# A change to a kernel

A Trainium2 kernel in raw Bass. Each change is traced through the code before it is run; then its result is given, and at the end why.

## The inputs

From the reference program:

~~~python
D_MODEL = 1024
BATCH = 1
SEQ = 256
DEPTH = 2
N_A_LAYERS = (DEPTH + 1) // 2
N_B_LAYERS = DEPTH // 2
N_DENSE = (DEPTH + 1) // 2
N_MOE = DEPTH // 2
MLA_HEADS = 8
QK_NOPE = 128
QK_ROPE = 64
V_HEAD = 128
Q_LORA = 384
KV_LORA = 256
ROPE_THETA = 10000.0
Q_BLOCK = 128
SWA_HEADS = 16
SWA_KV_HEADS = 2
SWA_HEAD_DIM = 64
WINDOW = 128
BLOCK = 128
REL_BUCKETS = 32
REL_MAX_DIST = 128
D_FF = 2816
N_EXPERTS = 8
TOP_K = 2
D_FF_EXPERT = 3584
EPS = 1e-6
NEG_INF = -1e30
kernel_name = "yoco_mla_swa_sink_t5_moe_trunk"
_drawn_inputs = setup_inputs
def setup_inputs(seed: int = 0) -> dict:
    key = jax.random.key(seed)
    ks = iter(jax.random.split(key, 40))
    f32 = jnp.float32
    def w(shape, fan_in):
        return jax.random.normal(next(ks), shape, f32) * (fan_in ** -0.5)
    def gain(shape):
        return 1.0 + 0.1 * jax.random.normal(next(ks), shape, f32)
    def small(shape, s=0.02):
        return s * jax.random.normal(next(ks), shape, f32)
    x = jax.random.normal(next(ks), (BATCH, SEQ, D_MODEL), f32)
    offset = jax.random.randint(next(ks), (BATCH, 1), 0, 1024, dtype=jnp.int32)
    positions = (offset + jnp.arange(SEQ, dtype=jnp.int32)[None, :]).astype(jnp.int32)
    kvw = SWA_KV_HEADS * SWA_HEAD_DIM
    return {
        "x": x,
        "positions": positions,
        "mla_w_in": w((N_A_LAYERS, D_MODEL, Q_LORA + KV_LORA + QK_ROPE), D_MODEL),
        "mla_g_q": gain((N_A_LAYERS, Q_LORA)),
        "mla_g_kv": gain((N_A_LAYERS, KV_LORA)),
        "mla_w_uq": w((N_A_LAYERS, Q_LORA, MLA_HEADS * (QK_NOPE + QK_ROPE)), Q_LORA),
        "mla_w_ukv": w((N_A_LAYERS, KV_LORA, MLA_HEADS * (QK_NOPE + V_HEAD)), KV_LORA),
        "mla_w_o": w((N_A_LAYERS, MLA_HEADS * V_HEAD, D_MODEL), MLA_HEADS * V_HEAD),
        "kv_g": gain((D_MODEL,)),
        "kv_w": w((D_MODEL, 2 * kvw), D_MODEL),
        "kv_b": small((2 * kvw,)),
        "swa_w_q": w((N_B_LAYERS, D_MODEL, SWA_HEADS * SWA_HEAD_DIM), D_MODEL),
        "swa_b_q": small((N_B_LAYERS, SWA_HEADS * SWA_HEAD_DIM)),
        "swa_sinks": small((N_B_LAYERS, SWA_HEADS), 0.5),
        "swa_w_o": w((N_B_LAYERS, SWA_HEADS * SWA_HEAD_DIM, D_MODEL), SWA_HEADS * SWA_HEAD_DIM),
        "swa_b_o": small((N_B_LAYERS, D_MODEL)),
        "rel_bias": small((REL_BUCKETS, SWA_HEADS), 0.5),
        "g_attn": gain((DEPTH, D_MODEL)),
        "g_ffn": gain((DEPTH, D_MODEL)),
        "ffn_w_gate": w((N_DENSE, D_MODEL, D_FF), D_MODEL),
        "ffn_w_up": w((N_DENSE, D_MODEL, D_FF), D_MODEL),
        "ffn_w_down": w((N_DENSE, D_FF, D_MODEL), D_FF),
        "moe_w_router": w((N_MOE, D_MODEL, N_EXPERTS), D_MODEL),
        "moe_w_gate": w((N_MOE, N_EXPERTS, D_MODEL, D_FF_EXPERT), D_MODEL),
        "moe_w_up": w((N_MOE, N_EXPERTS, D_MODEL, D_FF_EXPERT), D_MODEL),
        "moe_w_down": w((N_MOE, N_EXPERTS, D_FF_EXPERT, D_MODEL), D_FF_EXPERT),
        "g_final": gain((D_MODEL,)),
    }
def setup_inputs(seed=0):
    import zlib
    import numpy as np
    out = dict(_drawn_inputs(seed))
    spreads = {}
    factors = {'swa_b_q': 5.837, 'swa_sinks': 7.107}
    for name, (base, spread) in spreads.items():
        noise = np.random.default_rng([zlib.crc32(name.encode()), seed]).standard_normal(out[name].shape)
        drawn = base * np.exp(spread * noise) if base else spread * noise
        out[name] = __import__('jax').numpy.asarray(drawn.astype(out[name].dtype))
    for name, factor in factors.items():
        out[name] = (out[name] * factor).astype(out[name].dtype)
    return out
~~~

## The kernel

This version passes the check below. Parts that the changes do not touch are left out, as marked.

~~~python
from contextlib import ExitStack
import numpy as np
import concourse.bass as bass
from concourse import mybir
ALU = mybir.AluOpType
# ... lines 6 to 11 stand in the diff
D = 1024
KD = D // P
S = 256
TT = S // P
# ... lines 16 to 21 left out
AH, KVH, HD = 16, 2, 64
G = AH // KVH
# ... lines 24 to 26 left out
DFF = 2816
FC = 512
FCH = (DFF + FC - 1) // FC
# ... lines 30 to 37 stand in the diff
RING = 7
SLOT = 4096
C_ID, C_TRI, C_ONE, C_MLA, C_WIN, C_IOTA = 0, 128, 256, 384, 768, 1024
C_E8 = C_IOTA + SLOTS
# ... lines 42 to 44 left out
C_N = C_MH + TT
V_GA0, V_GF0, V_GA1, V_KVG, V_GQ, V_GKV, V_KVB, V_BQ = 0, 8, 16, 24, 32, 35, 37, 38
V_N = V_BQ + G
# ... lines 48 to 73 left out
class Semaphores:
    def __init__(self, sem):
# ... lines 76 to 90 left out
        self.act_chain = sem("act_chain")
# ... lines 92 to 98 left out
        self.xT_mm = sem("xT_mm")
        self.xT_ready = sem("xT_ready")
# ... lines 101 to 129 left out
        self.h_attn0 = sem("h_attn0")
        self.fgu_mm = sem("fgu_mm")
# ... lines 132 to 138 stand in the diff
        self.onehot_ready = sem("onehot_ready")
        self.bias_mm = sem("bias_mm")
# ... lines 141 to 165 left out
        self.counts_ready = sem("counts_ready")
# ... lines 167 to 172 stand in the diff
        self.y_ready_a = sem("y_ready_a")
        self.y_ready_v = sem("y_ready_v")
        self.y_last = sem("y_last")
# ... lines 176 to 184 left out
def build(nc, x, positions, w_in, g_q, g_kv, w_uq, w_ukv, w_o, kv_g, kv_w, kv_b, swa_w_q, swa_b_q,
# ... lines 186 to 193 stand in the diff
        ring = sb("ring", [P, RING, SLOT])
        h = sb("h", [P, TT, D])
        xn = sb("xn", [P, TT, D])
        xT = sb("xT", [P, KD, S])
        xT2 = sb("xT2", [P, KD, S])
        arena = sb("arena", [P, 12288])
        cst = sb("cst", [P, C_N])
        vecs = sb("vecs", [V_N, P])
        vecT = sb("vecT", [P, V_N])
# ... lines 203 to 211 left out
        slots = sb("slots", [P, TT, ITEMS_MAX + 1])
# ... lines 213 to 215 left out
        ident = cst[:, C_ID:C_ID + P]
        def gcol(base, k):
            return vecT[:, base + k:base + k + 1]
        used = [0]
        def carve(n, pattern=None, **dims):
            v = arena[:, used[0]:used[0] + n]
            used[0] += n
            return v.rearrange(pattern, **dims) if pattern else v
# ... lines 224 to 234 left out
        cosn = carve(TT * 2 * HALF, "p (t n) -> p t n", t=TT)
        ang = carve(6 * TT * HALF, "p (a t n) -> p a t n", a=6, t=TT)
        rtmp = carve(2 * MH * HALF, "p (a n) -> p a n", a=2)
        mstat = carve(MH * 8, "p (k n) -> p k n", k=MH)
# ... lines 239 to 251 stand in the diff
        posk = sb("posk", [P, 64])
        tabs_h = sb("tabs_h", [P, 2, 64])
        tabs = sb("tabs", [P, 64])
        used[0] = 0
        Q_BANK = (0, 5, 5, 5)
        sqT = carve(G * S, "p (k n) -> p k n", k=G)
# ... lines 258 to 265 stand in the diff
        used[0] = 0
        sel = carve(TT * SLOTS, "p (t n) -> p t n", t=TT)
        selg = carve(TT * SLOTS, "p (t n) -> p t n", t=TT)
        sgt = carve(TT * P, "p (t n) -> p t n", t=TT)
        xgT = carve(KD * SLOTS, "p (k n) -> p k n", k=KD)
        hh = carve(2 * FC, "p (a n) -> p a n", a=2)
        sg = carve(2 * FC, "p (a n) -> p a n", a=2)
        upl = carve(2 * FC, "p (a n) -> p a n", a=2)
        hhT = carve(2 * 4 * SLOTS, "p (a j n) -> p a j n", a=2, j=4)
        ysb = carve(D)
        grow = carve(D)
# ... lines 277 to 290 stand in the diff
        stream = [
            ("win_q", win[:, :, 0:QL], KD, QL, s.latq_mm, 2),
            ("win_kv", win[:, :, QL:QL + KVL + ROPE], KD, KVL + ROPE, s.latkv_mm, 2),
# ... lines 294 to 296 left out
            ("wo0", wo[:, :, 0:512], KD, 512, s.wo_mm, 4),
            ("wo1", wo[:, :, 512:1024], KD, 512, s.wo_mm, 4),
# ... lines 299 to 317 stand in the diff
            ("wq1", swq[:, 4:8, :], 4, D, s.sq_mm, 4),
            ("swo0", swo[:, :, 0:512], KD, 512, s.swo_mm, 4),
# ... lines 320 to 337 stand in the diff
        pieces += [("d", ECH - 2), ("d", ECH - 1)]
# ... lines 339 to 355 stand in the diff
            for t, landed in enumerate((s.x_loaded0, s.x_loaded1)):
                sp.dma_start(h[:, t, :], x[0, t * P:(t + 1) * P, :]).then_inc(landed, 16)
# ... lines 358 to 369 left out
            sp.dma_start(cst[:], consts).then_inc(s.consts_loaded, 16)
# ... lines 371 to 386 stand in the diff
                    else:
                        k0, c0 = pieces[m - RING]
                        sp.wait_ge(s.down_mm if k0 == "d" else s.gu_mm, i * ECH + (c0 + 2))
                    if kind == "d":
# ... lines 391 to 397 stand in the diff
            sp.wait_ge(s.counts_ready, 1)
            items = sp.value_load(n_items[0:1, 0:1], min_val=NE, max_val=ITEMS_MAX)
# ... lines 400 to 407 left out
        def _(pool):
# ... lines 409 to 450 left out
        def _(act):
# ... lines 452 to 477 left out
            for n in range(4):
                t, half = n // 2, n % 2
                act.wait_ge(s.ukv_v_mm, n + 1)
                act.copy(v_rows[:, t, half * 512:(half + 1) * 512], ps[:, n, :]).then_inc(s.v_ready, 1)
            for i in range(MH + 1):
# ... lines 483 to 489 left out
                if i >= 1:
                    act.wait_ge(s.pT_mm, i)
# ... lines 492 to 516 stand in the diff
            for t in range(TT):
                act.wait_ge(s.sv_mm, t + 1)
                act.copy(sv[:, t, :], ps[:, 7 if t == 0 else 5, 0:P]).then_inc(s.sv_ready, 1)
# ... lines 520 to 561 left out
            def silu_and_last(i, c, narrow):
                a = c % 2
                act.wait_ge(s.gu_mm, i * ECH + (c + 2))
                act.wait_ge(s.hh_ready, i * (2 * ECH) + (2 * max(c - 1, 0) + 1))
                if narrow:
                    act.activation(sg[0:NARROW, a, :], ps[0:NARROW, 2 * a, :], ACT.Silu).then_inc(s.sg_ready, 1)
# ... lines 568 to 576 stand in the diff
                m = NARROW if narrow else SLOTS
                act.copy(hhT[:, c % 2, :, 0:m], ps[:, 4, 0:4 * SLOTS].rearrange("p (j n) -> p j n", j=4)[:, :, 0:m]).then_inc(s.hhT_ready, 1)
            act.sem_inc(s.sg_ready, 1)
# ... lines 580 to 586 left out
            def act_item(i, narrow):
# ... lines 588 to 595 left out
                act.copy(xgT[:, 4:8, :].rearrange("p k n -> p (k n)"), ps[:, 3, 0:4 * SLOTS]).then_inc(s.xgT_ready_a, 1)
                hhT_evac(i, ECH - 1, narrow)
                act.wait_ge(s.down_mm, i * ECH + (ECH + 1))
# ... lines 599 to 606 stand in the diff
                with act.If(many > 0):
# ... lines 608 to 619 left out
        def _(pe):
# ... lines 621 to 744 left out
            out_product("wo", oT, 0, 1, s.wo_mm)
# ... lines 746 to 787 stand in the diff
                else:
                    pe.wait_ge(s.bias_ready, 2 * r)
                for j in range(2):
                    pe.matmul(ps[:, 7, j * 64:(j + 1) * 64], onehot[:, r % 2, j, P:S], tabs[:], start=True, stop=True)
# ... lines 792 to 819 stand in the diff
                if t == 1:
                    rows_to_T(2, 1, 0)
                pe.wait_ge(s.xT_ready, 10 + 4 * t)
# ... lines 823 to 914 left out
            def gather():
                for k in range(KD):
                    for t in range(TT):
# ... lines 918 to 934 stand in the diff
                piece_here(pe, i, "u", c)
# ... lines 936 to 938 left out
                if c != 1:
                    pe.wait_ge(s.hh_ready, i * (2 * ECH) + (2 * max(c - 1, 0) + 1))
                wg, wu = piece("g", c), piece("u", c)
                for k in range(KD):
                    if narrow:
                        lhs = xgT[:, k, 0:NARROW]
# ... lines 945 to 951 stand in the diff
                if j == 0:
                    pe.wait_ge(s.y_ready_a, i + 1)
                    pe.wait_ge(s.y_ready_v, i + 1)
# ... lines 955 to 969 left out
            def down(i, c, narrow):
# ... lines 971 to 976 left out
                for j in range(4):
                    if narrow:
                        lhs = hhT[:, c % 2, j, 0:NARROW]
                        first, last = c == 0 and j == 0, c == ECH - 1 and j == 3
# ... lines 981 to 988 stand in the diff
            pe.wait_ge(s.sel_ready, 3)
# ... lines 990 to 1018 left out
        def _(dve):
# ... lines 1020 to 1038 left out
            def evac_xT(n, t, off, dst, gain):
                dve.wait_ge(s.xT_mm, 2 * n + t + 1)
                for b in range(2):
                    src = ps[:, off + 2 * t + b, :].rearrange("p (k n) -> p k n", k=4)
                    o = dst[:, 4 * b:4 * b + 4, t * P:(t + 1) * P]
                    if gain is None:
                        dve.tensor_copy(o, src).then_inc(s.xT_ready, 1)
                    else:
                        g = vecT[:, gain + 4 * b:gain + 4 * b + 4].unsqueeze(2).to_broadcast([P, 4, P])
                        dve.tensor_tensor(o, src, g, ALU.mult).then_inc(s.xT_ready, 1)
# ... lines 1049 to 1143 left out
            dve.tensor_tensor(tabs[:].rearrange("p (k g v) -> p k v g", k=4, v=KVH), by_h[0], by_h[1], ALU.subtract).then_inc(s.delta_ready, 1)
            link(dve.tensor_copy(sinks[:].rearrange("p (g v) -> p v g", v=KVH), sinks_h[:].rearrange("p (v g) -> p v g", v=KVH)))
            def add_out(n, mm, done):
                t, half = n // 2, n % 2
# ... lines 1148 to 1161 stand in the diff
                for j in range(2):
                    dve.tensor_scalar(onehot[:, r % 2, j, :], posq[:], posk[:, 2 * r + j:2 * r + j + 1], None, ALU.is_ge).then_inc(s.onehot_ready, 1)
            def bias_out(r):
                dve.wait_ge(s.bias_mm, r + 1)
                for dst, c0, nk, m in ((bias1, 0, 4, C_WIN), (bias0, 128, 2, C_WIN + P)):
                    src = ps[:, 7, c0:c0 + nk * 32].rearrange("p (j k h) -> p j k h", j=2, k=nk)
# ... lines 1168 to 1208 stand in the diff
            def swa_scores(q):
# ... lines 1210 to 1302 left out
            def add_rows(i, j):
                t, half = j // 2, j % 2
# ... lines 1305 to 1307 left out
            def dve_item(i, narrow):
# ... lines 1309 to 1312 left out
                for t in range(TT):
                    dve.tensor_scalar(sel[:, t, :], iota, slots[:, t, bass.ds(i + 1, 1)], None, ALU.is_equal).then_inc(s.sel_ready, 1)
                for c in range(ECH):
                    a = c % 2
                    dve.wait_ge(s.sg_ready, i * (4 * ECH) + (4 * c + 5))
                    dve.wait_ge(s.tr_mm, i * ECH + (max(c - 1, 0) + 1))
# ... lines 1319 to 1326 stand in the diff
                dve.tensor_copy(xgT[:, 0:4, :].rearrange("p k n -> p (k n)"), ps[:, 2, 0:4 * SLOTS]).then_inc(s.xgT_ready_v, 1)
                dve.wait_ge(s.down_mm, i * ECH + (ECH + 1))
# ... lines 1329 to 1336 stand in the diff
                    dve_item(i, False)
# ... lines 1338 to 1346 left out
def kernel(**inputs):
# ... lines 1348 to 1351 left out
    for name in _INS:
        a = np.ascontiguousarray(inputs[name])
        arrays["in_" + name] = a
        args.append(nc.dram_tensor("in_" + name, a.shape, mybir.dt.from_np(a.dtype), kind="ExternalInput").ap())
    arrays["consts"] = constants()
    args.append(nc.dram_tensor("consts", (P, C_N), F32, kind="ExternalInput").ap())
    args.append(nc.dram_tensor("out_0", (1, S, D), F32, kind="ExternalOutput").ap())
# ... lines 1359 to 1361 left out
~~~

## The check

Each version is built for the chip and then run in the instruction-level simulator with its race detector on. The run must end, and the outputs must be finite and agree with the reference within bounds. A version can fail by a data race, a semaphore race, a deadlock, NaN or inf, wrong values, a read of memory that it has not written, or a refusal by the build. The simulator fills memory that was never written with NaN and refuses most reads of bytes that still belong to an earlier tile.

## Change 1, to the kernel above

~~~diff
--- before.py
+++ after.py
@@ -6,6 +6,7 @@
 ACT = mybir.ActivationFunctionType
 AX = mybir.AxisListType
 F32 = mybir.dt.float32
+F32R = mybir.dt.float32r
 I32 = mybir.dt.int32
 U32 = mybir.dt.uint32
 P = 128
@@ -30,8 +31,8 @@
 NE, DFE = 8, 3584
 ECH = DFE // FC
 SLOTS = 96
-SG_N = SLOTS // 32
 NARROW = 64
+REST = SLOTS - NARROW
 SWEEPS = -(-S // SLOTS)
 ITEMS_MAX = NE * SWEEPS
 LASTQ = 256
@@ -132,7 +133,12 @@
         self.fsg_ready = sem("fsg_ready")
         self.fhh_ready = sem("fhh_ready")
         self.ftr_mm = sem("ftr_mm")
-        self.fhhT_ready = sem("fhhT_ready")
+        self.fhhT_hi_ready = sem("fhhT_hi_ready")
+        self.fhhT_lo_ready = sem("fhhT_lo_ready")
+        self.whi_ready = sem("whi_ready")
+        self.wlo_ready = sem("wlo_ready")
+        self.xg_ready = sem("xg_ready")
+        self.xhi_ready = sem("xhi_ready")
         self.fdown_mm = sem("fdown_mm")
         self.fh_added = sem("fh_added")
         self.delta_ready = sem("delta_ready")
@@ -167,6 +173,7 @@
         self.gu_mm = sem("gu_mm")
         self.sg_ready = sem("sg_ready")
         self.hh_ready = sem("hh_ready")
+        self.hh_first = sem("hh_first")
         self.tr_mm = sem("tr_mm")
         self.hhT_ready = sem("hhT_ready")
         self.down_mm = sem("down_mm")
@@ -186,8 +193,13 @@
           swa_sinks, swa_w_o, swa_b_o, rel_bias, g_attn, g_ffn, f_gate, f_up, f_down, w_router,
           e_gate, e_up, e_down, g_final, consts, out):
     with ExitStack() as ctx:
+        at = {}
         def sb(name, shape, dt=F32):
-            return ctx.enter_context(nc.sbuf_tensor(name, shape, dt))
+            t = ctx.enter_context(nc.sbuf_tensor(name, shape, dt))
+            at[name] = nc.sbuf_base - 4 * int(np.prod(shape[1:]))
+            return t
+        def over(name, shape, under, columns):
+            return nc.alloc_sbuf_tensor_at(name, shape, F32R, offset=at[under] + 4 * columns)
         ps = ctx.enter_context(nc.psum_tensor("ps", [P, 8, 512], F32))
         s = Semaphores(lambda name: ctx.enter_context(nc.semaphore(name)))
         slot_landed = [s.slot0, s.slot1, s.slot2, s.slot3, s.slot4, s.slot5, s.slot6]
@@ -239,13 +251,20 @@
         kT = xn[:].rearrange("p t n -> p (t n)").rearrange("p (k n) -> p k n", k=MH)
         v_rows = xT[:].rearrange("p k n -> p (k n)").rearrange("p (t n) -> p t n", t=TT)
         oT = xT2
-        used[0] = 0
-        fhhT = carve(2 * 4 * S, "p (a j n) -> p a j n", a=2, j=4)
+        used[0] = 2 * 6 * S
+        fhhT_hi = over("fhhT_hi", [P, 6, S], "arena", 0)
+        fhhT_lo = over("fhhT_lo", [P, 6, S], "arena", 6 * S)
+        xT_hi = over("xT_hi", [P, KD, S], "xT", 0)
+        xT_lo = over("xT_lo", [P, KD, S], "xT2", 0)
+        w_hi = over("w_hi", [P, 2, SLOT // 2], "ring", 5 * SLOT)
+        w_lo = over("w_lo", [P, 2, SLOT // 2], "ring", 6 * SLOT)
         fhh = carve(2 * FC, "p (a n) -> p a n", a=2)
         fsg = carve(2 * FC, "p (a n) -> p a n", a=2)
+        BIAS0 = used[0]
         bias0 = carve(AH * P, "p (k n) -> p k n", k=AH)
         bias1 = carve(AH * S, "p (k n) -> p k n", k=AH)
         onehot = carve(2 * 2 * S, "p (a j n) -> p a j n", a=2, j=2)
+        assert used[0] <= 12288
         posq_i = sb("posq_i", [P, S], I32)
         posq = sb("posq", [P, S])
         posk_i = sb("posk_i", [P, 64], I32)
@@ -258,8 +277,8 @@
         skT = carve(S)
         sv = carve(TT * P, "p (t n) -> p t n", t=TT)
         spT = carve(2 * 3 * P, "p (k n) -> p k n", k=2)
-        assert used[0] <= 4096
-        used[0] = 4096 + AH * 3 * P
+        assert used[0] <= BIAS0
+        used[0] = BIAS0 + AH * 3 * P
         sstat = carve(8 * 2 * AH, "p (a b n) -> p a b n", a=8, b=2)
         soT = xT2
         bo_row = xn[:, 0, :]
@@ -277,14 +296,8 @@
         gfin = carve(D)
         assert used[0] <= 12288
         BIAS_ROUNDS = S // 8
-        def bias_rounds(u):
-            return range(min(4 * max(u - 1, 0), BIAS_ROUNDS), min(4 * u, BIAS_ROUNDS))
         def rows_of(w):
             return w.rearrange("(k p) n -> p k n", p=P)
-        def slot_view(n, k):
-            sl = (n + RING_OFF) % RING
-            return lambda cols: ring[:, sl, 0:k * cols].rearrange("p (k n) -> p k n", k=k)
-        RING_OFF = 5
         win, wuq, wukv, wo = (rows_of(w[0]) for w in (w_in, w_uq, w_ukv, w_o))
         fg, fu, fd = (rows_of(w[0]) for w in (f_gate, f_up, f_down))
         kvw, swq, swo = rows_of(kv_w), rows_of(swa_w_q[0]), rows_of(swa_w_o[0])
@@ -299,19 +312,46 @@
         ]
         def f_cols(c):
             return min(FC, DFF - c * FC)
-        def ffn_gu(c):
-            n = f_cols(c)
-            return [("fg%d" % c, fg[:, :, c * FC:c * FC + n], KD, n, s.fgu_mm, 2 * c + 2),
-                    ("fu%d" % c, fu[:, :, c * FC:c * FC + n], KD, n, s.fgu_mm, 2 * c + 2)]
-        downs = [(c, t, half) for c in range(FCH - 2) for t in range(TT) for half in range(2)]
-        downs += [(c, t, half) for t in range(TT) for c in (FCH - 2, FCH - 1) for half in range(2)]
-        def ffn_d(c):
-            last = max(n for n, d in enumerate(downs) if d[0] == c)
-            return [("fd%d" % c, fd[:, 4 * c:4 * c + f_cols(c) // P, :], f_cols(c) // P, D, s.fdown_mm, last + 1)]
-        stream += ffn_gu(0)
-        for c in range(1, FCH):
-            stream += ffn_gu(c) + ffn_d(c - 1)
-        stream += ffn_d(FCH - 1)
+        units = []
+        for c in range(FCH):
+            nk = SLOT // 2 // f_cols(c)
+            for kind in "gu":
+                units += [(kind, c, k0, nk, f_cols(c)) for k0 in range(0, KD, nk)]
+            if c >= 1:
+                units += [("d", c - 1, half, f_cols(c - 1) // P, 512) for half in range(2)]
+        units.append(("d", FCH - 1, 0, f_cols(FCH - 1) // P, D))
+        NU = len(units)
+        def units_of(kind, c):
+            return [q for q, u in enumerate(units) if u[0] == kind and u[1] == c]
+        downs = [(c, t, half, units_of("d", c)[half]) for c in range(FCH - 1) for half in range(2) for t in range(TT)]
+        downs += [(FCH - 1, t, half, NU - 1) for t in range(TT) for half in range(2)]
+        def used_up(q):
+            if units[q][0] == "d":
+                return s.fdown_mm, 1 + max(n for n, d in enumerate(downs) if d[3] == q)
+            return s.fgu_mm, sum(1 for u in units[:q + 1] if u[0] != "d")
+        rows_T_after = {(0, 0): units_of("g", 1)[0], (0, 1): units_of("g", 1)[1]}
+        for c in range(1, FCH - 1):
+            rows_T_after[(c, 0)] = units_of("d", c - 1)[1]
+            rows_T_after[(c, 1)] = units_of("g", c + 1)[0]
+        for t in range(TT):
+            rows_T_after[(FCH - 1, t)] = units_of("d", FCH - 2)[0]
+        def rows_T_of(q):
+            return [ct for ct in rows_T_after if rows_T_after[ct] == q]
+        BIAS_UNIT0 = 1
+        assert BIAS_UNIT0 + BIAS_ROUNDS <= NU
+        def bias_round_of(q):
+            return q - BIAS_UNIT0 if 0 <= q - BIAS_UNIT0 < BIAS_ROUNDS else None
+        def ffn_piece(kind, c):
+            name, n, last = "f%s%d" % (kind, c), f_cols(c), units_of(kind, c)[-1]
+            if kind == "d":
+                return (name, fd[:, 4 * c:4 * c + n // P, :], n // P, D, s.wlo_ready, last + 1)
+            return (name, (fg if kind == "g" else fu)[:, :, c * FC:c * FC + n], KD, n, s.wlo_ready, last + 1)
+        FFN0 = len(stream)
+        for c in range(FCH):
+            stream += [ffn_piece("g", c), ffn_piece("u", c)]
+            if c >= 1:
+                stream.append(ffn_piece("d", c - 1))
+        stream.append(ffn_piece("d", FCH - 1))
         stream += [
             ("kvw", kvw, KD, 256, s.sv_mm, 2),
             ("wq0", swq[:, 0:4, :], 4, D, s.sq_mm, 4),
@@ -320,18 +360,25 @@
             ("swo1", swo[:, :, 512:1024], KD, 512, s.swo_mm, 4),
         ]
         DENSE = len(stream)
-        assert (DENSE + RING_OFF) % RING == 0
         where = {t[0]: n for n, t in enumerate(stream)}
-        def fills(n):
-            v = n + RING_OFF
-            return v // RING + (1 if v % RING >= RING_OFF else 0)
+        slot_of = [5, 6] + [n % 5 for n in range(DENSE - 2)]
+        fill_of = [sum(1 for m in range(n + 1) if slot_of[m] == slot_of[n]) for n in range(DENSE)]
+        expert_slots = [5, 6] + [slot_of[n] for n in range(DENSE - 5, DENSE)]
+        assert sorted(expert_slots) == list(range(RING))
+        def earlier_fill(n, slot):
+            return max([m for m in range(n) if slot_of[m] == slot], default=None)
         def w_of(name):
             n = where[name]
             _, _, k, cols, _, _ = stream[n]
-            return slot_view(n, k)(cols)
+            return ring[:, slot_of[n], 0:k * cols].rearrange("p (k n) -> p k n", k=k)
         def weights_here(eng, name):
             n = where[name]
-            eng.wait_ge(slot_landed[(n + RING_OFF) % RING], 16 * fills(n))
+            eng.wait_ge(slot_landed[slot_of[n]], 16 * fill_of[n])
+        def unit_of_weights(q):
+            kind, c, k0, nk, cols = units[q]
+            w = w_of("f%s%d" % (kind, c))
+            w = w[:, :, k0 * cols:(k0 + 1) * cols] if kind == "d" else w[:, k0:k0 + nk, :]
+            return [w] + [v[:, q % 2, 0:nk * cols].rearrange("p (k n) -> p k n", k=nk) for v in (w_hi, w_lo)]
         pieces = [("g", 0), ("u", 0), ("g", 1), ("u", 1)]
         for c in range(2, ECH):
             pieces += [("g", c), ("u", c), ("d", c - 2)]
@@ -339,17 +386,29 @@
         NP = len(pieces)
         assert NP % RING == 0
         ppos = {p_: m for m, p_ in enumerate(pieces)}
-        base_fill = (DENSE + RING_OFF) // RING
+        dense_fills = [slot_of.count(sl) for sl in range(RING)]
         def piece_here(eng, i, kind, c):
             m = ppos[(kind, c)]
-            extra = 1 if m % RING >= RING_OFF else 0
-            eng.wait_ge(slot_landed[m % RING], i * (16 * NP // RING) + 16 * (base_fill + m // RING + extra))
+            sl = expert_slots[m % RING]
+            eng.wait_ge(slot_landed[sl], i * (16 * NP // RING) + 16 * (dense_fills[sl] + m // RING + 1))
         def piece(kind, c):
-            sl = ppos[(kind, c)] % RING
+            sl = expert_slots[ppos[(kind, c)] % RING]
             return ring[:, sl, :].rearrange("p (k n) -> p k n", k=4 if kind == "d" else KD)
         eg = e_gate[0].rearrange("e (k p) f -> p e k f", p=P)
         eu = e_up[0].rearrange("e (k p) f -> p e k f", p=P)
         ed = e_down[0].rearrange("e (k p) n -> p e k n", p=P)
+        def x_gained(t, b):
+            v = (fsg if t == 0 else fhh)[:, b, :]
+            return v.rearrange("p (k n) -> p k n", k=4)
+        def hidden_T_place(part, c, t):
+            j0 = 0 if c < FCH - 1 else 4
+            return part[:, j0:j0 + f_cols(c) // P, t * P:(t + 1) * P]
+        def hidden_T_rows(part, c):
+            j0 = 0 if c < FCH - 1 else 4
+            return part[:, j0:j0 + f_cols(c) // P, :]
+        def hidden_T_bank(c, t):
+            c0 = 0 if c < FCH - 1 else t * f_cols(c)
+            return ps[:, 4, c0:c0 + f_cols(c)].rearrange("p (j n) -> p j n", n=P)
         block = ctx.enter_context(nc.Block())
         @block.sync
         def _(sp):
@@ -371,16 +430,16 @@
             for dst, src in loads:
                 sp.dma_start(dst, src, allow_slow_non_contiguous=dst.dtype == I32).then_inc(s.smalls_loaded, 16)
             for n, (name, src, k, cols, _, _) in enumerate(stream):
-                if n >= RING:
-                    sp.wait_ge(stream[n - RING][4], stream[n - RING][5])
-                sl = (n + RING_OFF) % RING
-                sp.dma_start(slot_view(n, k)(cols), src).then_inc(slot_landed[sl], 16)
+                old = earlier_fill(n, slot_of[n])
+                if old is not None:
+                    sp.wait_ge(stream[old][4], stream[old][5])
+                sp.dma_start(w_of(name), src).then_inc(slot_landed[slot_of[n]], 16)
             def load_item(i, expert, first):
                 for m, (kind, c) in enumerate(pieces):
                     if m < RING:
                         if first:
-                            old = stream[DENSE - RING + m]
-                            sp.wait_ge(old[4], old[5])
+                            old = earlier_fill(DENSE, expert_slots[m])
+                            sp.wait_ge(*(stream[old][4:6] if m >= 2 else used_up(NU - 1)))
                         else:
                             k0, c0 = pieces[m - RING + NP]
                             sp.wait_ge(s.down_mm if k0 == "d" else s.gu_mm, i * ECH + (c0 + 2 - ECH))
@@ -391,7 +450,7 @@
                         src = ed[:, expert, 4 * c:4 * c + 4, :]
                     else:
                         src = (eg if kind == "g" else eu)[:, expert, :, c * FC:(c + 1) * FC]
-                    sp.dma_start(piece(kind, c), src).then_inc(slot_landed[m % RING], 16)
+                    sp.dma_start(piece(kind, c), src).then_inc(slot_landed[expert_slots[m % RING]], 16)
             load_item(0, 0, True)
             with sp.Fori(1, NE) as i:
                 load_item(i, i, False)
@@ -492,25 +551,38 @@
                     if i >= 3:
                         act.wait_ge(s.pv_mm, i - 2)
                     act.copy(pT[:, (i - 1) % 2, :], ps[:, 4 + (i - 1) % 2, 0:3 * P]).then_inc(s.pT_ready, 1)
+            def w_hi_part(q):
+                w, hi, _ = unit_of_weights(q)
+                weights_here(act, "f%s%d" % units[q][:2])
+                if q >= 2:
+                    act.wait_ge(*used_up(q - 2))
+                act.copy(hi, w).then_inc(s.whi_ready, 1)
+            w_hi_part(0)
+            w_hi_part(1)
             for t in range(TT):
                 act.wait_ge(s.h_attn0, 2 * t + 2)
                 squares(t)
-            for u in range(2 * FCH + 1):
-                if u < 2 * FCH:
-                    n = f_cols(u // 2)
-                    act.wait_ge(s.fgu_mm, u + 1)
-                    if u >= 2:
-                        act.wait_ge(s.fhh_ready, u - 1)
-                    act.activation(fsg[:, u % 2, 0:n], ps[:, 2 * (u % 2), 0:n], ACT.Silu).then_inc(s.fsg_ready, 1)
-                if u >= 1:
-                    c, t, n = (u - 1) // 2, (u - 1) % 2, f_cols((u - 1) // 2)
-                    act.wait_ge(s.ftr_mm, u)
-                    if c >= 2:
-                        act.wait_ge(s.fdown_mm, 4 * (c - 1))
-                    act.copy(fhhT[:, c % 2, 0:n // P, t * P:(t + 1) * P],
-                             ps[:, 4, 0:n].rearrange("p (j n) -> p j n", n=P)).then_inc(s.fhhT_ready, 1)
-            for t in range(TT):
-                act.wait_ge(s.fh_added, 4 * FCH - 4 * (TT - 1 - t))
+                for b in range(2):
+                    act.wait_ge(s.xg_ready, 2 * t + b + 1)
+                    act.copy(xT_hi[:, 4 * b:4 * b + 4, t * P:(t + 1) * P], x_gained(t, b)).then_inc(s.xhi_ready, 1)
+            for q in range(2, NU + 2):
+                if q < NU:
+                    w_hi_part(q)
+                kind, c = units[q - 2][:2]
+                if kind == "g" and q - 2 == units_of("g", c)[-1]:
+                    n = f_cols(c)
+                    act.wait_ge(*used_up(q - 2))
+                    if c >= 1:
+                        act.wait_ge(s.fhh_ready, 2 * c)
+                    for t in range(TT):
+                        act.activation(fsg[:, t, 0:n], ps[:, 2 * t, 0:n], ACT.Silu).then_inc(s.fsg_ready, 1)
+                for c, t in rows_T_of(q - 2):
+                    act.wait_ge(s.ftr_mm, 2 * c + t + 1)
+                    if 1 <= c < FCH - 1:
+                        act.wait_ge(*used_up(units_of("d", c - 1)[-1]))
+                    act.copy(hidden_T_place(fhhT_hi, c, t), hidden_T_bank(c, t)).then_inc(s.fhhT_hi_ready, 1)
+            for t in range(TT):
+                act.wait_ge(s.fh_added, 4 * FCH - 2 * (TT - 1 - t))
                 squares(t)
             act.wait_ge(s.kT_mm, 2)
             act.activation(skT, ps[:, 4, 0:S], ACT.Identity, bias=gcol(V_KVB, 0)).then_inc(s.kT_ready, 1)
@@ -568,9 +640,8 @@
                     act.copy(upl[0:NARROW, a, :], ps[64:64 + NARROW, 2 * a + 1, :]).then_inc(s.sg_ready, 3)
                     return
                 act.activation(sg[0:SLOTS, a, :], ps[0:SLOTS, 2 * a, :], ACT.Silu).then_inc(s.sg_ready, 1)
-                for g in range(SG_N):
-                    src = ps[96:128, 2 * a + g // 2, (g % 2) * LASTQ:(g % 2 + 1) * LASTQ]
-                    act.copy(upl[32 * g:32 * g + 32, a, 0:LASTQ], src).then_inc(s.sg_ready, 1)
+                act.copy(upl[0:NARROW, a, LASTQ:FC], ps[64:64 + NARROW, 2 * a + 1, 0:LASTQ]).then_inc(s.sg_ready, 1)
+                act.copy(upl[NARROW:SLOTS, a, :], ps[SLOTS:P, 2 * a, :]).then_inc(s.sg_ready, 2)
             def hhT_evac(i, c, narrow):
                 act.wait_ge(s.tr_mm, i * ECH + (c + 2))
                 act.wait_ge(s.down_mm, i * ECH + (max(c - 1, 0) + 1))
@@ -599,8 +670,7 @@
                 if narrow:
                     act.copy(ysb[0:NARROW, 0:512], ps[0:NARROW, 5, :]).then_inc(s.y_ready_a, 1)
                     return
-                for g in range(2):
-                    act.copy(ysb[32 * g:32 * g + 32, 768:1024], ps[96:128, 5, g * LASTQ:(g + 1) * LASTQ]).then_inc(s.act_chain, 1)
+                act.copy(ysb[NARROW:SLOTS, 512:1024], ps[SLOTS:P, 5, :]).then_inc(s.act_chain, 1)
                 act.copy(ysb[0:SLOTS, 0:512], ps[0:SLOTS, 5, :]).then_inc(s.y_ready_a, 1)
             with act.Fori(0, items) as i:
                 many = act.value_load(wide[0:1, bass.ds(i, 1)], min_val=0, max_val=1)
@@ -746,42 +816,64 @@
             out_product("wo", oT, 1, 0, s.wo_mm)
             rows_to_T(1, 0, 4)
             out_product("wo", oT, 1, 1, s.wo_mm)
-            def ffn_products(c, t):
-                u, n = 2 * c + t, f_cols(c)
-                if c == 0:
-                    pe.wait_ge(s.xT_ready, 6 + 2 * t)
-                weights_here(pe, "fg%d" % c)
-                weights_here(pe, "fu%d" % c)
-                if u >= 2:
-                    pe.wait_ge(s.fhh_ready, u - 1)
-                rounds = list(bias_rounds(u))
-                for b, name in ((0, "fg%d" % c), (1, "fu%d" % c)):
-                    w = w_of(name)
-                    for k in range(KD):
-                        mm = pe.matmul(ps[:, 2 * t + b, 0:n], xT[:, k, t * P:(t + 1) * P], w[:, k, :], start=(k == 0), stop=(k == KD - 1))
-                        if k % 4 == 2 and rounds:
-                            bias_round(rounds.pop(0))
+            def ffn_passes(out, lhs, rhs_hi, rhs_lo, nk, first, last, t):
+                c = slice(t * P, (t + 1) * P)
+                for k in range(nk):
+                    pe.matmul(out, lhs[0][:, k, c], rhs_hi[:, k, :], start=(first and k == 0), stop=False)
+                    pe.matmul(out, lhs[1][:, k, c], rhs_hi[:, k, :], start=False, stop=False)
+                yield
+                for k in range(nk):
+                    mm = pe.matmul(out, lhs[0][:, k, c], rhs_lo[:, k, :], start=False, stop=(last and k == nk - 1))
+                yield mm
+            def gu_passes(q, t):
+                kind, c, k0, nk, cols = units[q]
+                _, hi, lo = unit_of_weights(q)
+                x = [v[:, k0:k0 + nk, :] for v in (xT_hi, xT_lo)]
+                return ffn_passes(ps[:, 2 * t + (kind == "u"), 0:cols], x, hi, lo, nk, k0 == 0, k0 + nk == KD, t)
+            def gu_unit(q):
+                kind, c, k0, _, _ = units[q]
+                if k0 == 0 and c >= 1:
+                    pe.wait_ge(*((s.fsg_ready, 2 * c) if kind == "g" else (s.fhh_ready, 2 * c)))
+                pe.wait_ge(s.whi_ready, q + 1)
+                passes = [gu_passes(q, t) for t in range(TT)]
+                for p_ in passes:
+                    next(p_)
+                bias_round(bias_round_of(q))
+                pe.wait_ge(s.wlo_ready, q + 1)
+                for p_ in passes:
+                    mm = next(p_)
                 mm.then_inc(s.fgu_mm, 1)
+            def d_unit(q):
+                c, nk = units[q][1], units[q][3]
+                _, hi, lo = unit_of_weights(q)
+                hid = [hidden_T_rows(v, c) for v in (fhhT_hi, fhhT_lo)]
+                pe.wait_ge(s.whi_ready, q + 1)
+                for n, (_, t, half, qd) in enumerate(downs):
+                    if qd != q:
+                        continue
+                    pe.wait_ge(s.fhhT_hi_ready, 2 * c + t + 1)
+                    pe.wait_ge(s.fhhT_lo_ready, 2 * c + t + 1)
+                    if n >= 2:
+                        pe.wait_ge(s.fh_added, n - 1)
+                    h0 = half * 512 if c == FCH - 1 else 0
+                    p_ = ffn_passes(ps[:, 5 + n % 2, :], hid, hi[:, :, h0:h0 + 512], lo[:, :, h0:h0 + 512], nk, True, True, t)
+                    next(p_)
+                    if n == 0 or downs[n - 1][3] != q:
+                        bias_round(bias_round_of(q))
+                        pe.wait_ge(s.wlo_ready, q + 1)
+                    next(p_).then_inc(s.fdown_mm, 1)
             def ffn_T(c, t):
-                u = 2 * c + t
-                pe.wait_ge(s.fhh_ready, u + 1)
-                if u >= 1:
-                    pe.wait_ge(s.fhhT_ready, u)
+                pe.wait_ge(s.fhh_ready, 2 * c + t + 1)
+                if (c, t) not in ((0, 0), (FCH - 1, 1)):
+                    pe.wait_ge(s.fhhT_hi_ready, 2 * c + t)
+                    pe.wait_ge(s.fhhT_lo_ready, 2 * c + t)
+                bank = hidden_T_bank(c, t)
                 for j in range(f_cols(c) // P):
-                    mm = pe.transpose(ps[:, 4, j * P:(j + 1) * P], fhh[:, t, j * P:(j + 1) * P], ident)
+                    mm = pe.transpose(bank[:, j, :], fhh[:, t, j * P:(j + 1) * P], ident)
                 mm.then_inc(s.ftr_mm, 1)
-            def ffn_down(n):
-                c, t, half = downs[n]
-                weights_here(pe, "fd%d" % c)
-                w, nj = w_of("fd%d" % c), f_cols(c) // P
-                pe.wait_ge(s.fhhT_ready, 2 * c + t + 1)
-                if n >= 2:
-                    pe.wait_ge(s.fh_added, n - 1)
-                for j in range(nj):
-                    mm = pe.matmul(ps[:, 5 + n % 2, :], fhhT[:, c % 2, j, t * P:(t + 1) * P], w[:, j, half * 512:(half + 1) * 512],
-                                   start=(j == 0), stop=(j == nj - 1))
-                mm.then_inc(s.fdown_mm, 1)
             def bias_round(r):
+                if r is None:
+                    return
                 pe.wait_ge(s.onehot_ready, 4 * r // 2 + 2)
                 if r == 0:
                     pe.wait_ge(s.delta_ready, 1)
@@ -792,28 +884,26 @@
                     mm = pe.matmul(ps[:, 7, 128 + j * 32:128 + (j + 1) * 32], onehot[0:64, r % 2, j, 0:P], tabs[0:64, 0:32],
                                    start=True, stop=True)
                 mm.then_inc(s.bias_mm, 1)
-            for c in range(FCH):
-                ffn_products(c, 0)
-                if c == 0:
+            pe.wait_ge(s.xT_ready, 6)
+            pe.wait_ge(s.whi_ready, 2)
+            pe.wait_ge(s.wlo_ready, 2)
+            for t in range(TT):
+                if t == 1:
                     rows_to_T(1, 1, 4)
-                if c >= 1:
-                    ffn_T(c - 1, 1)
-                ffn_products(c, 1)
-                ffn_T(c, 0)
-                if 1 <= c < FCH - 1:
-                    for n in range(4 * (c - 1), 4 * c):
-                        ffn_down(n)
-            n0 = 4 * (FCH - 2)
-            for n in range(n0, n0 + 4):
-                ffn_down(n)
-            ffn_T(FCH - 1, 1)
-            ffn_down(n0 + 4)
-            ffn_down(n0 + 5)
+                    pe.wait_ge(s.xT_ready, 8)
+                for q in range(2):
+                    p_ = gu_passes(q, t)
+                    next(p_)
+                    mm = next(p_)
+                    if t == 1:
+                        mm.then_inc(s.fgu_mm, 1)
+            bias_round(bias_round_of(1))
+            for q in range(2, NU):
+                (d_unit if units[q][0] == "d" else gu_unit)(q)
+                for c, t in rows_T_of(q):
+                    ffn_T(c, t)
             rows_to_T(2, 0, 0)
-            ffn_down(n0 + 6)
-            ffn_down(n0 + 7)
             weights_here(pe, "kvw")
-            pe.wait_ge(s.fhhT_ready, 2 * FCH)
             pe.wait_ge(s.biasrows_loaded, 16 * 8)
             w = w_of("kvw")
             for t in range(TT):
@@ -918,17 +1008,13 @@
                         mm = pe.matmul(ps[:, 2 + k // 4, (k % 4) * SLOTS:(k % 4 + 1) * SLOTS], xn[:, t, k * P:(k + 1) * P], sel[:, t, :],
                                        start=(t == 0), stop=(t == TT - 1))
                 mm.then_inc(s.gath_mm, 1)
-            def grouped(bank, stationary, streams, first, last):
-                for g in range(SG_N):
-                    lhs = stationary[:, 32 * g:32 * g + 32]
-                    for b, rhs in enumerate(streams[:-1]):
-                        pe.matmul(ps[32 * g:32 * g + 32, bank + b, 0:rhs.shape[1]], lhs, rhs, start=first, stop=last,
-                                  skip_group_check=True)
-                for g in range(SG_N):
-                    mm = pe.matmul(ps[96:128, bank + g // 2, (g % 2) * LASTQ:(g % 2 + 1) * LASTQ],
-                                   stationary[:, 32 * g:32 * g + 32], streams[-1], start=(first and g % 2 == 0), stop=last,
-                                   skip_group_check=True)
-                return mm
+            def wide_step(bank, slots, left, right, first, last):
+                lo, hi = slots[:, 0:NARROW], slots[:, NARROW:SLOTS]
+                pe.matmul(ps[0:NARROW, bank, :], lo, left, start=first, stop=last)
+                pe.matmul(ps[NARROW:SLOTS, bank, :], hi, left, start=first, stop=last)
+                pe.matmul(ps[SLOTS:P, bank, :], hi, right, start=first, stop=last)
+                pe.matmul(ps[0:NARROW, bank + 1, 0:LASTQ], lo, right[:, 0:LASTQ], start=first, stop=last)
+                return pe.matmul(ps[64:64 + NARROW, bank + 1, 0:LASTQ], lo, right[:, LASTQ:2 * LASTQ], start=first, stop=last)
             def products(i, c, narrow):
                 a = c % 2
                 piece_here(pe, i, "g", c)
@@ -945,7 +1031,7 @@
                         pe.matmul(ps[0:NARROW, 2 * a, :], lhs, wg[:, k, :], start=(k == 0), stop=(k == KD - 1))
                         mm = pe.matmul(ps[64:64 + NARROW, 2 * a + 1, :], lhs, wu[:, k, :], start=(k == 0), stop=(k == KD - 1))
                         continue
-                    mm = grouped(2 * a, xgT[:, k, :], [wg[:, k, :], wu[:, k, 0:LASTQ], wu[:, k, LASTQ:FC]], k == 0, k == KD - 1)
+                    mm = wide_step(2 * a, xgT[:, k, :], wg[:, k, :], wu[:, k, :], k == 0, k == KD - 1)
                 mm.then_inc(s.gu_mm, 1)
             def scatter(i, j):
                 t, half = j // 2, j % 2
@@ -981,8 +1067,8 @@
                         pe.matmul(ps[0:NARROW, 5, :], lhs, w[:, j, 0:512], start=first, stop=last)
                         mm = pe.matmul(ps[64:64 + NARROW, 6, :], lhs, w[:, j, 512:1024], start=first, stop=last)
                         continue
-                    mm = grouped(5, hhT[:, c % 2, j, :], [w[:, j, 0:512], w[:, j, 512:768], w[:, j, 768:1024]],
-                                 c == 0 and j == 0, c == ECH - 1 and j == 3)
+                    mm = wide_step(5, hhT[:, c % 2, j, :], w[:, j, 0:512], w[:, j, 512:1024],
+                                   c == 0 and j == 0, c == ECH - 1 and j == 3)
                 mm.then_inc(s.down_mm, 1)
             for q in (s.gu_mm, s.tr_mm, s.down_mm, s.gath_mm, s.sgt_mm, s.scat_mm):
                 pe.sem_inc(q, 1)
@@ -1148,14 +1234,34 @@
                 dve.wait_ge(mm, n + 1)
                 hv = h[:, t, half * 512:(half + 1) * 512]
                 dve.tensor_tensor(hv, hv, ps[:, n, :], ALU.add).then_inc(done, 1)
+            def w_lo_part(q):
+                w, hi, lo = unit_of_weights(q)
+                weights_here(dve, "f%s%d" % units[q][:2])
+                dve.wait_ge(s.whi_ready, q + 1)
+                if q >= 2:
+                    dve.wait_ge(*used_up(q - 2))
+                dve.tensor_tensor(lo, w, hi.bitcast(F32), ALU.subtract).then_inc(s.wlo_ready, 1)
+            def evac_xT_split(t):
+                dve.wait_ge(s.xT_mm, 2 + t + 1)
+                for b in range(2):
+                    src = ps[:, 4 + 2 * t + b, :].rearrange("p (k n) -> p k n", k=4)
+                    g = vecT[:, V_GF0 + 4 * b:V_GF0 + 4 * b + 4].unsqueeze(2).to_broadcast([P, 4, P])
+                    dve.tensor_tensor(x_gained(t, b), src, g, ALU.mult).then_inc(s.xg_ready, 1)
+                for b in range(2):
+                    part = (slice(None), slice(4 * b, 4 * b + 4), slice(t * P, (t + 1) * P))
+                    dve.wait_ge(s.xg_ready, 2 * t + b + 1)
+                    dve.wait_ge(s.xhi_ready, 2 * t + b + 1)
+                    dve.tensor_tensor(xT_lo[part], x_gained(t, b), xT_hi[part].bitcast(F32), ALU.subtract).then_inc(s.xT_ready, 1)
+            w_lo_part(0)
+            w_lo_part(1)
             add_out(0, s.wo_mm, s.h_attn0)
             add_out(1, s.wo_mm, s.h_attn0)
             norm_rows(0)
             add_out(2, s.wo_mm, s.h_attn0)
-            evac_xT(1, 0, 4, xT, V_GF0)
+            evac_xT_split(0)
             add_out(3, s.wo_mm, s.h_attn0)
             norm_rows(1)
-            evac_xT(1, 1, 4, xT, V_GF0)
+            evac_xT_split(1)
             def onehots(r):
                 if r >= 2:
                     dve.wait_ge(s.bias_mm, r - 1)
@@ -1168,41 +1274,51 @@
                     mask = cst[:, m:m + nk * 64].rearrange("p (k j) -> p j k", k=nk)[:, 2 * r:2 * r + 2, :]
                     o = dst.rearrange("p h (k j) -> p j k h", k=nk)[:, 2 * r:2 * r + 2]
                     dve.tensor_tensor(o, src, mask.unsqueeze(3).to_broadcast([P, 2, nk, AH]), ALU.add).then_inc(s.bias_ready, 1)
-            def ffn_hidden(u):
-                n = f_cols(u // 2)
-                dve.wait_ge(s.fsg_ready, u + 1)
-                if u >= 2:
-                    dve.wait_ge(s.ftr_mm, u - 1)
-                dve.tensor_tensor(fhh[:, u % 2, 0:n], fsg[:, u % 2, 0:n], ps[:, 2 * (u % 2) + 1, 0:n], ALU.mult).then_inc(s.fhh_ready, 1)
+            def ffn_hidden(c, t):
+                n = f_cols(c)
+                dve.wait_ge(s.fsg_ready, 2 * c + t + 1)
+                if c >= 1:
+                    dve.wait_ge(s.ftr_mm, 2 * (c - 1) + t + 1)
+                dve.tensor_tensor(fhh[:, t, 0:n], fsg[:, t, 0:n], ps[:, 2 * t + 1, 0:n], ALU.mult).then_inc(s.fhh_ready, 1)
+            def hidden_T_lo(c, t):
+                dve.wait_ge(s.fhhT_hi_ready, 2 * c + t + 1)
+                dve.tensor_tensor(hidden_T_place(fhhT_lo, c, t), hidden_T_bank(c, t),
+                                  hidden_T_place(fhhT_hi, c, t).bitcast(F32), ALU.subtract).then_inc(s.fhhT_lo_ready, 1)
             def ffn_add(n):
-                c, t, half = downs[n]
+                c, t, half, _ = downs[n]
                 dve.wait_ge(s.fdown_mm, n + 1)
                 hv = h[:, t, half * 512:(half + 1) * 512]
-                before = [m for m in range(n) if downs[m][1:] == (t, half)]
+                before = [m for m in range(n) if downs[m][1:3] == (t, half)]
                 if before:
                     dve.wait_ge(s.fh_added, before[-1] + 1)
                 dve.tensor_tensor(hv, hv, ps[:, 5 + n % 2, :], ALU.add).then_inc(s.fh_added, 1)
-            onehots(0)
-            for u in range(2 * FCH):
-                c = u // 2
-                for r in bias_rounds(u):
-                    if r + 1 < BIAS_ROUNDS:
-                        onehots(r + 1)
-                    bias_out(r)
-                ffn_hidden(u)
-                if u % 2 == 1 and 1 <= c < FCH - 1:
-                    for n in range(4 * (c - 1), 4 * c):
+            for q in range(1, NU):
+                if q >= 2:
+                    w_lo_part(q)
+                if bias_round_of(q) is not None:
+                    onehots(bias_round_of(q))
+                if q >= 2:
+                    kind, c = units[q - 2][:2]
+                    if kind == "u" and q - 2 == units_of("u", c)[-1]:
+                        dve.wait_ge(*used_up(q - 2))
+                        for t in range(TT):
+                            ffn_hidden(c, t)
+                    for c, t in rows_T_of(q - 2):
+                        hidden_T_lo(c, t)
+                if bias_round_of(q - 1) is not None:
+                    bias_out(bias_round_of(q - 1))
+                for n, d in enumerate(downs):
+                    if d[3] == q - 1:
                         ffn_add(n)
-            n0 = 4 * (FCH - 2)
-            for n in range(n0, n0 + 4):
-                ffn_add(n)
+            bias_out(bias_round_of(NU - 1))
+            n0 = 4 * (FCH - 1)
+            ffn_add(n0)
+            ffn_add(n0 + 1)
             norm_rows(0)
-            ffn_add(n0 + 4)
-            ffn_add(n0 + 5)
+            ffn_add(n0 + 2)
+            ffn_add(n0 + 3)
             evac_xT(2, 0, 0, xT2, V_KVG)
             evac_xT(2, 0, 0, xT, V_GA1)
-            ffn_add(n0 + 6)
-            ffn_add(n0 + 7)
             norm_rows(1)
             evac_xT(2, 1, 0, xT2, V_KVG)
             evac_xT(2, 1, 0, xT, V_GA1)
@@ -1319,8 +1435,9 @@
                     if narrow:
                         dve.tensor_tensor(hh[0:NARROW, a, :], sg[0:NARROW, a, :], upl[0:NARROW, a, :], ALU.mult).then_inc(s.hh_ready, 2)
                     else:
-                        dve.tensor_tensor(hh[0:SLOTS, a, 0:LASTQ], sg[0:SLOTS, a, 0:LASTQ], ps[0:SLOTS, 2 * a + 1, 0:LASTQ], ALU.mult).then_inc(s.hh_ready, 1)
-                        dve.tensor_tensor(hh[0:SLOTS, a, LASTQ:FC], sg[0:SLOTS, a, LASTQ:FC], upl[0:SLOTS, a, 0:LASTQ], ALU.mult).then_inc(s.hh_ready, 1)
+                        dve.tensor_tensor(hh[0:NARROW, a, 0:LASTQ], sg[0:NARROW, a, 0:LASTQ], ps[0:NARROW, 2 * a + 1, 0:LASTQ], ALU.mult).then_inc(s.hh_first, 1)
+                        dve.tensor_tensor(hh[0:NARROW, a, LASTQ:FC], sg[0:NARROW, a, LASTQ:FC], upl[0:NARROW, a, LASTQ:FC], ALU.mult).then_inc(s.hh_ready, 1)
+                        dve.tensor_tensor(hh[NARROW:SLOTS, a, :], sg[NARROW:SLOTS, a, :], upl[NARROW:SLOTS, a, :], ALU.mult).then_inc(s.hh_ready, 1)
                     if c < 4:
                         add_rows(i, c)
                 dve.wait_ge(s.gath_mm, i + 3)
@@ -1329,8 +1446,8 @@
                 if narrow:
                     dve.tensor_copy(ysb[0:NARROW, 512:1024], ps[64:64 + NARROW, 6, :]).then_inc(s.y_ready_v, 1)
                 else:
-                    dve.tensor_copy(ysb[64:96, 768:1024], ps[96:128, 6, 0:LASTQ]).then_inc(s.y_last, 1)
-                    dve.tensor_copy(ysb[0:SLOTS, 512:768], ps[0:SLOTS, 6, 0:LASTQ]).then_inc(s.y_ready_v, 1)
+                    dve.tensor_copy(ysb[0:NARROW, 512:768], ps[0:NARROW, 6, 0:LASTQ]).then_inc(s.y_last, 1)
+                    dve.tensor_copy(ysb[0:NARROW, 768:1024], ps[64:64 + NARROW, 6, 0:LASTQ]).then_inc(s.y_ready_v, 1)
             with dve.Fori(0, items) as i:
                 many = dve.value_load(wide[0:1, bass.ds(i, 1)], min_val=0, max_val=1)
                 with dve.If(many > 0):
~~~

### Trace

**Step 1. Inventory, in diff order.**
- `F32R` and `REST` are added and `SG_N` goes.
- New semaphores: `fhhT_hi/lo_ready`, `whi/wlo_ready`, `xg_ready`, `xhi_ready`, `hh_first`.
- `over` aliases F32R tensors: `fhhT_hi/lo` on `arena`, `xT_hi/lo` on `xT`/`xT2`, `w_hi/w_lo` on ring slots 5 and 6.
- The arena offsets move with `BIAS0`.
- Dense FFN work becomes `units`, `downs`, `rows_T_after` and bias rounds. The stream gets `slot_of` and `fill_of`; experts get `expert_slots`.
- SP waits change. ACT gains `w_hi_part`, `xT_hi` copies and a new Silu/evacuation loop.
- PE gets three-pass products, new transposes in bank 4 and `wide_step`. DVE gets `w_lo_part`, `evac_xT_split`, `hidden_T_lo` and new MoE evacuations.

**Step 2. Arena and aliases.** `fhhT_hi` covers columns 0..1535, `fhhT_lo` 1536..3071, `fhh` 3072..4095 and `fsg` 4096..5119. `BIAS0`=5120, `bias0` ends at 7168, `bias1` at 11264, `onehot` at 12288. The assert holds exactly. `sstat` starts at 11264, after the bias tables. `w_hi` is 2·2048=4096 columns, one slot. The bases come from `nc.sbuf_base` minus the size; these large sizes are 4 KiB multiples, so end padding is not a concern. The allocator's internals are not shown.

**Step 3. Does `xT_lo` overwrite `oT` early?** `oT = xT2`. `evac_xT_split(0)` writes columns 0:128 after DVE waited for `wo_mm` 2 and later 3, so both t=0 products are done. PE may still run product (1,1), which uses the t=1 columns. Columns 128:256 follow `add_out(3)`, with `wo_mm` at 4. `xT_hi` covers `v_rows`; its copy follows `xg_ready`, which follows a PE transpose issued after the value products. These close.

**Step 4. x split counts.** `xT_ready` gains 2 per t, so 6 and 8, as PE waits. The later evacuations still bring 10 and 14. Transposes for t=1 use banks 6 and 7; the wait for 8 covers them before bias round 0 writes bank 7. `x_gained(0)` lies in `fsg`, later overwritten by Silu after `fgu_mm` 2, which needs `xT_ready` 8. No early overwrite.

**Step 5. Units.** FCH=6. c=0 has g 0,1 and u 2,3. c=1 has g 4,5, u 6,7 and d(0) 8,9. The pattern runs to d(3) 26,27; then g5=28, u5=29, d(4)=30,31, d(5)=32. NU=33, so bias rounds 0..31 sit on units 1..32. The last d unit has nk=2 and 1024 columns, again 2048 elements.

**Step 6. Operand buffers.** ACT writes `w_hi[q%2]` after `used_up(q-2)`. DVE reads it after `whi_ready` q+1 and writes `w_lo` after the same use. PE waits for both before completing the unit. Raw slots are released on `wlo_ready`, which includes ACT's read through DVE's wait. The first use of slots 5 and 6 follows the latent products because ACT has waited for attention matmuls later in PE order. Both parts are written as F32R before PE reads them; hi·hi, lo·hi and hi·lo form the product, leaving only the tiny lo·lo term.

**Step 7. First and middle trips, for a deadlock.** PE unit 4 needs `fsg_ready` 2; ACT gives it at loop q=3 after `fgu_mm` 2. T(0,0) follows unit 4 and needs `fhh_ready` 1; DVE reaches it at q=5, whose waits need only unit 3 and `bias_mm` 3. T(0,1) needs hi/lo 1, made at q=6, which needs unit 4. Unit 8 needs hi/lo 2, made at q=7. Unit 9 has n=2 waiting for `fh_added` 1; DVE adds n=0 at q=9, after `w_lo_part(9)`, which needs unit 7. Round r needs `bias_ready` 2r, made in the DVE iteration equal to its unit. No cycle.

**Step 8. Last trip.** T(5,0) and T(5,1) follow unit 30 and need `hidden(5)`, made at DVE q=31 from unit 29. Unit 32 waits for hi/lo 11 and 12. n=22 needs `fh_added` 21, and DVE adds n=20 after `bias_out(31)`, whose matmul is inside n=20. ACT's final squares wait for 22 and 24, matching h rows 0 and 1 complete. The removed `fhhT_ready, 2 * FCH` wait is replaced by those in `d_unit`.

**Step 9. Hidden transpose storage.** For c=1..4 ACT waits for the final down unit of c-1 before overwriting `fhhT_hi`; DVE waits behind ACT. c=5 uses rows 4 and 5. Is bank 4 safe? `(FCH - 1, 1)` skips the evacuation waits. Its columns 256:512 are disjoint from T(5,0)'s 0:256, but nothing orders its PE write against ACT's read of the first half. By the Trainium skill's PSUM page, the same bank and quadrant collide even at different bytes. That is a genuine open ordering.

**Step 10. Does it coincide?** At q=32 ACT first does `w_hi_part(32)`, a 2048-element copy of about 2 µs startable once unit 30 completes. The two short transposes should finish during it. DVE then performs `w_lo_part(32)` after that copy, while ACT reads both halves of bank 4, so the DVE and ACT reads probably separate too. A detector by bytes or actual overlap stays quiet; one requiring bank ordering objects.

**Step 11. Ring.** With the five omitted-region and printed entries before FFN taken as seven in total, DENSE is 30; the asserted permutation guards the slots whatever that total. Slots 5 and 6 wait for `used_up(NU - 1)`, `fdown_mm` 24. Others wait for their last dense readers. `dense_fills` includes each slot's previous landings; each item adds three fills per slot.

**Step 12. MoE wide path.** `wide_step` writes bank b in quadrants 0–1, 2 and 3, and bank b+1 in 0–1 and 2–3. Each bank × quadrant has one accumulation group, so a start clears no neighbour's bits. Partition starts are 0, 64 and 96. `upl[0:64]` gets the right quarter and `upl[64:96]` the whole up row. Increments 1+1+2 keep 4 per chunk; `hh_ready` keeps 2, with the first DVE write preceding them in its FIFO. Final `ysb` pieces cover all 96 rows and 1024 columns, ACT in bank 5 and DVE in bank 6. Whether the group check accepts these quadrant groups without `skip_group_check` is not printed.

**Step 13. Weighing.** No certain fault was found. The riskiest access is T(5,1) in bank 4. Its bytes are kept apart by `c0 = 0 if c < FCH - 1 else t * f_cols(c)`, and its overlap is hidden only by the preceding weight copy. The forecast is a pass, with a bank conflict as the main alternative.

Verdict before the run: it passes the check (chance of passing: 68 in 100).

### Result

The version failed with a data race.

~~~text
PsumBankConflict: PSUM bank conflict (core 0): Activation READ(ps) and the earlier PE WRITE(ps) both use PSUM bank 4, partitions 0-31, and nothing orders them: the earlier instruction is PE instruction #1213 and engine Activation is only synchronized with PE instructions through #1211.
Prior Instruction I-2765 :  PE Matmult out=[dt.float32@ps_set+2432:[[4096, 128], [1, 128]]] in=[dt.float32@cst_set:[[1163, 128], [1, 128]], dt.float32@arena_set+3712:[[12288, 128], [1, 128]]] start_tensor_calc=True stop_tensor_calc=True is_transpose=True tile_size=(128, 128) tile_position=(0, 0)  update:S[ftr_mm]++1
Current Instruction I-863 : ACT TensorCopy wait:S[ftr_mm]>=11 out=[dt.float32r@fhhT_hi_49_set+1024:[[1536, 128], [256, 2], [1, 128]]] in=[dt.float32@ps_set+2048:[[4096, 128], [1, 256]]]  update:S[fhhT_hi_ready]++1
~~~

## Trying a fix

Step 9 found this. PE #1213 is T(5,1), writing `ps_set+2432`. Activation's T(5,0) copy reads bank 4 after `ftr_mm` 11, synchronized through #1211. The repair can make T(5,1) wait for both T(5,0) evacuations; dropping `(FCH - 1, 1)` does so.

~~~diff
--- before.py
+++ after.py
@@ -865,5 +865,5 @@
             def ffn_T(c, t):
                 pe.wait_ge(s.fhh_ready, 2 * c + t + 1)
-                if (c, t) not in ((0, 0), (FCH - 1, 1)):
+                if (c, t) != (0, 0):
                     pe.wait_ge(s.fhhT_hi_ready, 2 * c + t)
                     pe.wait_ge(s.fhhT_lo_ready, 2 * c + t)
~~~

T(5,1) now waits for `fhhT_hi_ready` and `fhhT_lo_ready` 11. ACT and DVE produce these in their q=32 iterations from T(5,0), and their earlier waits need only unit 30, round 29 and T(5,0), so no cycle forms. No count or space changes. The later bank 4 user follows the waits for 12 in `d_unit`. The remaining risk is a fault later in the run that this stop hid, chiefly in `wide_step` or the expert slots. Chance of passing: 84 in 100.

The patched version passed the check.

The pass confirms that T(5,1) behind both evacuations of T(5,0) closes the bank 4 conflict without a deadlock or a later fault in this check; the version was not run on a chip. It cures the fault: ACT and DVE each read that bank, and T(5,1) now comes after both reads of T(5,0). The wait for `fhhT_lo_ready` 11 orders both by itself, because DVE gives that count only after its own wait for `fhhT_hi_ready` 11; a wait for `fhhT_hi_ready` 11 alone would leave DVE's read open. It gives up issuing the last two transposes back to back. No other printed transpose drops these waits wrongly: T(0,0) has no earlier evacuation to await.

## Why change 1 failed

The rule is in the message and on the Trainium skill's PSUM page: two engines must be kept apart by bank and quadrant, whichever bytes they touch. Before the change `if u >= 1:` followed by `pe.wait_ge(s.fhhT_ready, u)` held every transpose after the first behind the previous evacuation. On a chip a coincidence in time raises `PSUM_COLLISION` and can corrupt the read; whether the accesses coincide there is not run.

The trace in hindsight. Step 9 reached the fault. Step 10 then discarded it because "The two short transposes should finish during" `w_hi_part(32)`. That copy's duration is not an ordering. Step 10 also assumed that a detector might look only at bytes or actual overlap, although Step 9 had already quoted the bank rule.

Step 10's remark that the DVE and ACT reads "probably separate" rests on timing too. In the failing version `hidden_T_lo(5, 0)` waits for `fhhT_hi_ready` 11, which ACT's first copy gives, so ACT's second copy stays unordered with it. In the patched version T(5,1) waits for `fhhT_lo_ready` 11 and ACT's second copy waits for T(5,1), which orders that pair as well.

Step 13 was therefore wrong to say "No certain fault was found". Its remark that the bytes are kept apart is true, but disjoint bytes in one bank and quadrant protect nothing. Step 11's "five omitted-region and printed entries" is garbled: the 30 it states needs seven entries before the dense FFN, since 7 + 18 + 5 = 30. Four of the seven are printed, and the left-out lines likely hold the other three. Step 12's "right quarter" is wrong as well: `upl[0:NARROW, a, LASTQ:FC]` holds columns 256 to 511, the right half of the 512-column up row.

To carry over. When a change packs two PE outputs into one PSUM bank and drops the wait between them, check that each ACT or DVE access to that bank is ordered with every PE write that can be in flight, and with the other engine's reads, by bank and quadrant. An expected duration in between orders nothing.
